# A change to a kernel

A Trainium2 kernel in Tile. Each change is traced through the code before it is run; then its result is given, and at the end why.

## The inputs

From the reference program:

~~~python
D_MODEL = 1024
BATCH = 1
SEQ = 256
DEPTH = 1
D_A = D_MODEL // 2
GMLP_GROUPS = 4
GMLP_CHUNK = 128
D_B = D_MODEL // 2
CONV_WIDTH = 31
HEAD_DIM = 64
N_HEADS = D_MODEL // 128
D_C = N_HEADS * HEAD_DIM
MOBA_BLOCK = 256
MOBA_TOPK = 3
Q_CHUNK = 128
N_BRANCH = 3
D_BRANCH = 512
W_IN_COLS = 3 * D_A + 3 * D_B + 4 * D_C + N_BRANCH * D_MODEL
ALPHA = (2 * DEPTH) ** 0.25
BETA = (8 * DEPTH) ** -0.25
LN_EPS = 1e-5
kernel_name = "hybrid_gmlp_conformer_moba_deepnorm"
_first_inputs = setup_inputs
_narrow_inputs = setup_inputs
_drawn_inputs = setup_inputs
def setup_inputs(seed: int = 0) -> dict:
    key = jax.random.key(seed)
    ks = jax.random.split(key, 16)
    f32 = jnp.float32
    cg_t = GMLP_CHUNK
    return {
        "x": jax.random.normal(ks[0], (BATCH, SEQ, D_MODEL), f32),
        "w_in": jax.random.normal(ks[1], (DEPTH, D_MODEL, W_IN_COLS), f32) * D_MODEL ** -0.5,
        "sg_w": jax.random.normal(ks[2], (DEPTH, GMLP_GROUPS, cg_t, cg_t), f32) * cg_t ** -0.5,
        "sg_b": 1.0 + 0.01 * jax.random.normal(ks[3], (DEPTH, GMLP_GROUPS, cg_t), f32),
        "v_ln_g": 1.0 + 0.02 * jax.random.normal(ks[4], (DEPTH, D_A), f32),
        "v_ln_b": 0.02 * jax.random.normal(ks[5], (DEPTH, D_A), f32),
        "conv_w": jax.random.normal(ks[6], (DEPTH, CONV_WIDTH, D_B), f32) * CONV_WIDTH ** -0.5,
        "conv_b": 0.02 * jax.random.normal(ks[7], (DEPTH, D_B), f32),
        "cv_ln_g": 1.0 + 0.02 * jax.random.normal(ks[8], (DEPTH, D_B), f32),
        "cv_ln_b": 0.02 * jax.random.normal(ks[9], (DEPTH, D_B), f32),
        "w_branch": jax.random.normal(ks[10], (DEPTH, N_BRANCH, D_BRANCH, D_MODEL), f32) * (D_BRANCH ** -0.5) * BETA,
        "w_out": jax.random.normal(ks[11], (DEPTH, D_MODEL, D_MODEL), f32) * (D_MODEL ** -0.5) * BETA,
        "ln_g": 1.0 + 0.02 * jax.random.normal(ks[12], (DEPTH, D_MODEL), f32),
        "ln_b": 0.02 * jax.random.normal(ks[13], (DEPTH, D_MODEL), f32),
    }
def setup_inputs(seed=0):
    import zlib
    import numpy as np
    out = dict(_first_inputs(seed))
    spreads = {}
    factors = {'sg_b': 8.0,
     'v_ln_g': 8.0,
     'v_ln_b': 8.0,
     'conv_b': 8.0,
     'cv_ln_g': 8.0,
     'cv_ln_b': 8.0,
     'ln_g': 2.886,
     'ln_b': 2.747}
    for name, (base, spread) in spreads.items():
        noise = np.random.default_rng([zlib.crc32(name.encode()), seed]).standard_normal(out[name].shape)
        drawn = base * np.exp(spread * noise) if base else spread * noise
        out[name] = jnp.asarray(drawn.astype(out[name].dtype))
    for name, factor in factors.items():
        out[name] = (out[name] * factor).astype(out[name].dtype)
    return out
def setup_inputs(seed=0):
    out = dict(_narrow_inputs(seed))
    wider = {'sg_b': 12.0,
     'v_ln_g': 9.47,
     'v_ln_b': 8.46,
     'cv_ln_g': 8.6,
     'cv_ln_b': 8.63,
     'ln_g': 3.24,
     'ln_b': 3.25}
    for name, times in wider.items():
        mean = out[name].mean()
        out[name] = (mean + times * (out[name] - mean)).astype(out[name].dtype)
    return out
def setup_inputs(seed=0):
    import zlib
    import numpy as np
    out = dict(_drawn_inputs(seed))
    spreads = {}
    factors = {}
    for name, (base, spread) in spreads.items():
        noise = np.random.default_rng([zlib.crc32(name.encode()), seed]).standard_normal(out[name].shape)
        drawn = base * np.exp(spread * noise) if base else spread * noise
        out[name] = jnp.asarray(drawn.astype(out[name].dtype))
    for name, factor in factors.items():
        out[name] = (out[name] * factor).astype(out[name].dtype)
    return out
~~~

## The kernel

This version passes the check below.

~~~python
from contextlib import ExitStack
import concourse.bass as bass
import concourse.tile as tile
from concourse import mybir
from concourse.masks import make_identity
from concourse._compat import with_exitstack
F32 = mybir.dt.float32
F32R = mybir.dt.float32r
BF16 = mybir.dt.bfloat16
AF = mybir.ActivationFunctionType
ALU = mybir.AluOpType
AX = mybir.AxisListType
P = 128
S = 256
D = 1024
KD = D // P
DA = 512
G = 4
H = 8
HD = 64
TAPS = 31
NCH = 4
EPS = 1e-5
ALPHA = 2.0 ** 0.25
BIG = 3.0e38
DIST = 384
WARM = 14
MIDDLE, LATE = slice(512, 704), slice(704, 1024)
CONV = 2
SPLITS = {2: 4, 3: 4, 38: 2, 39: 2, 40: 4, 41: 4}
A_U, A_V, A_G, B_VAL, B_GLU, B_G, C_Q, C_K, C_V, C_G, MERGE = [DA * i for i in range(11)]
PLAN = [
    ("tok", "a_v", A_V), ("ch", "b_glu", B_GLU), ("ch", "b_val", B_VAL), ("ch", "c_q", C_Q),
    ("ch", "c_k", C_K), ("tok", "c_v", C_V), ("tok", "a_u", A_U), ("tok", "a_g", A_G),
    ("ch", "c_g", C_G), ("ch", "b_g", B_G),
    ("tok", "m0a", MERGE), ("tok", "m0b", MERGE + 512), ("br", "br0", 0),
    ("tok", "m2a", MERGE + 2 * D), ("tok", "m2b", MERGE + 2 * D + 512), ("br", "br2", 2),
    ("tok", "m1a", MERGE + D), ("tok", "m1b", MERGE + D + 512), ("br", "br1", 1),
    ("out", "out", 0), ("out", "out", 512),
]
NW = 2 * len(PLAN)
def lay_out_weights(np, w_in, w_branch, w_out):
    parts = []
    for kind, _, c in PLAN:
        for half in range(2):
            if kind == "tok":
                a = w_in[512 * half:512 * (half + 1), c:c + 512].reshape(4, P, 1, 512)
            elif kind == "ch":
                a = w_in[:, c + 256 * half:c + 256 * (half + 1)].reshape(8, P, 2, P)
            elif kind == "br":
                a = w_branch[c][:, 512 * half:512 * (half + 1)].reshape(4, P, 1, 512)
            else:
                a = w_out[512 * half:512 * (half + 1), c:c + 512].reshape(4, P, 1, 512)
            parts.append(a.transpose(1, 2, 0, 3).reshape(P, 2048))
    return np.stack(parts)
@with_exitstack
def hybrid_kernel(ctx: ExitStack, tc: tile.TileContext, xt, x, wts, sgw, chan, rows, out):
    nc = tc.nc
    const = ctx.enter_context(tc.tile_pool(name="const", bufs=1))
    wp = ctx.enter_context(tc.tile_pool(name="wp", bufs=4))
    big = ctx.enter_context(tc.tile_pool(name="big", bufs=19))
    work = ctx.enter_context(tc.tile_pool(name="work", bufs=2))
    mm_ps = ctx.enter_context(tc.tile_pool(name="mm_ps", bufs=4, space=bass.MemoryType.PSUM))
    aux_ps = ctx.enter_context(tc.tile_pool(name="aux_ps", bufs=4, space=bass.MemoryType.PSUM))
    def one(shape, name, dt=F32):
        return const.tile(shape, dt, name=name)
    def four(shape, name, dt=F32):
        return big.tile([P, *shape], dt, name=name, tag="four")
    def steps(n, pieces):
        return [slice(n // pieces * i, n // pieces * (i + 1)) for i in range(pieces)]
    def split(hi, lo, src):
        nc.scalar.copy(hi, src)
        nc.vector.tensor_tensor(lo, src, hi.bitcast(F32), op=ALU.subtract)
    def mm3(o, s, m, start, stop):
        nc.tensor.matmul(o, s[0], m[0], start=start, stop=False)
        nc.tensor.matmul(o, s[0], m[1], start=False, stop=False)
        nc.tensor.matmul(o, s[1], m[0], start=False, stop=stop)
    xh = [four([4, S], f"xh{n}", F32R) for n in range(2)]
    xl = [four([4, S], f"xl{n}", F32R) for n in range(2)]
    raws, his, los = {}, {}, {}
    def load(i, pieces=1):
        raws[i] = wp.tile([P, 2048], F32, name="raw", bufs=3)
        for w in steps(2048, pieces):
            nc.sync.dma_start(raws[i][:, w], wts[i][:, w])
    def split_w(i, pieces=1):
        his[i] = wp.tile([P, 2048], F32R, name="hi")
        los[i] = wp.tile([P, 2048], F32R, name="lo")
        for w in steps(2048, pieces):
            split(his[i][:, w], los[i][:, w], raws[i][:, w])
    idle = one([P, S], "idle", BF16)
    nc.vector.memset(idle, 0.0)
    spare = aux_ps.tile([P, 512], F32, name="aux")
    for _ in range(WARM):
        nc.tensor.matmul(spare[:, 0:S], idle[:, 0:P], idle, start=True, stop=True)
    xr = [four([4, S], f"xr{n}") for n in range(2)]
    for i in range(2):
        raws[i] = wp.tile([P, 2048], F32, name="raw", bufs=3)
        his[i] = wp.tile([P, 2048], F32R, name="hi")
        los[i] = wp.tile([P, 2048], F32R, name="lo")
    for k in range(KD):
        q, kk = divmod(k, 4)
        w = slice(512 * kk, 512 * (kk + 1))
        nc.sync.dma_start(xr[q][:, kk], xt[:, k])
        for n in steps(512, 2 if k == 0 else 1):
            w = slice(512 * kk + n.start, 512 * kk + n.stop)
            nc.sync.dma_start(raws[q][:, w], wts[q][:, w])
    load(2, 2)
    for k in range(KD):
        q, kk = divmod(k, 4)
        w = slice(512 * kk, 512 * (kk + 1))
        with tc.manual_schedule(engines={mybir.EngineType.Activation, mybir.EngineType.DVE}):
            split(xh[q][:, kk], xl[q][:, kk], xr[q][:, kk])
            for n in steps(512, 2 if k == 0 else 1):
                w = slice(512 * kk + n.start, 512 * kk + n.stop)
                split(his[q][:, w], los[q][:, w], raws[q][:, w])
    load(3, 2)
    ident = one([P, P], "ident")
    make_identity(nc, ident)
    ch = one([P, NCH, TAPS + 4], "ch")
    sg_raw = one([P, G, P], "sg_raw")
    vec = four([2, DA], "vec")
    nc.sync.dma_start(vec.rearrange("p a d -> p (a d)"), rows[0:1024].partition_broadcast(P))
    vg, vb = vec[:, 0], vec[:, 1]
    nhalf = one([P, 2], "nhalf")
    nc.gpsimd.memset(nhalf, -0.5)
    ones = one([P, P], "ones")
    nc.gpsimd.memset(ones, 1.0 / DA)
    dist = one([P, DIST], "dist")
    nc.gpsimd.iota(dist[:, 0:P], pattern=[[-1, P]], base=0, channel_multiplier=1,
                   allow_small_or_imprecise_dtypes=True)
    nc.gpsimd.iota(dist[:, P:], pattern=[[-1, S]], base=P, channel_multiplier=1,
                   allow_small_or_imprecise_dtypes=True)
    nc.gpsimd.affine_select(out=dist[:, 0:P], in_=dist[:, 0:P], compare_op=ALU.is_ge, fill=BIG,
                            base=0, pattern=[[-1, P]], channel_multiplier=1)
    nc.gpsimd.affine_select(out=dist[:, P:], in_=dist[:, P:], compare_op=ALU.is_ge, fill=BIG,
                            base=P, pattern=[[-1, S]], channel_multiplier=1)
    glu = one([P, NCH, TAPS - 1 + S], "glu")
    nc.gpsimd.memset(glu[:, :, 0:TAPS - 1], 0.0)
    def more_loads():
        nc.sync.dma_start(ch, chan)
        nc.sync.dma_start(sg_raw, sgw)
        nc.gpsimd.affine_select(out=sg_raw, in_=sg_raw, compare_op=ALU.is_ge, fill=0.0, base=0,
                                pattern=[[0, G], [1, P]], channel_multiplier=-1)
    def rstd_of(var, name):
        n = var.shape[1]
        ve = work.tile([P, n], F32, name=name + "e")
        nc.vector.tensor_scalar(ve, var, EPS, None, op0=ALU.add)
        r = work.tile([P, n], F32, name=name)
        nc.gpsimd.tensor_tensor(r, ve, nhalf[:, 0:n], op=ALU.pow)
        return r
    def layer_norm_rows(dst, src, mean, rstd, g, b):
        nc.vector.scalar_tensor_tensor(dst, src, mean, g, op0=ALU.subtract, op1=ALU.mult)
        nc.vector.scalar_tensor_tensor(dst, dst, rstd, b, op0=ALU.mult, op1=ALU.add)
    def gemm_tok(i, cons, mid):
        pts = [mm_ps.tile([P, 512], F32, name="mm") for _ in range(2)]
        for k in range(KD):
            q, kk = divmod(k, 4)
            for n in steps(512, 2 if (i, k) == (0, 0) else 1):
                cols = slice(512 * kk + n.start, 512 * kk + n.stop)
                w = (his[i + q][:, cols], los[i + q][:, cols])
                for t in range(2):
                    mm3(pts[t][:, n], tuple(z[q][:, kk, P * t:P * (t + 1)] for z in (xh, xl)), w,
                        k == 0 and n.start == 0, k == KD - 1)
            if k == 3:
                mid()
        for t in range(2):
            cons(t, pts[t])
    def gemm_ch(i):
        pt = mm_ps.tile([P, 2, S], F32, name="mm")
        for c in range(2):
            for k in range(KD):
                cols = slice(P * (KD * c + k), P * (KD * c + k + 1))
                mm3(pt[:, c], (his[i][:, cols], los[i][:, cols]),
                    (xh[k // 4][:, k % 4], xl[k // 4][:, k % 4]), k == 0, k == KD - 1)
        return pt
    vn = four([2, DA], "vn")
    ya = four([2, DA], "ya")
    def use_a_v(t, pt):
        st = work.tile([P, 6], F32, name="st")
        nc.vector.bn_stats(st, pt)
        mv = work.tile([P, 2], F32, name="mv")
        nc.vector.bn_aggr(mv, st)
        r = rstd_of(mv[:, 1:2], "vr")
        layer_norm_rows(vn[:, t], pt, mv[:, 0:1], r, vg, vb)
    def spatial(t):
        pz = aux_ps.tile([P, G, P], F32, name="aux")
        for g in range(G):
            nc.tensor.matmul(pz[:, g], sg_raw[:, g], vn[:, t, P * g:P * (g + 1)], start=True, stop=True)
        nc.vector.tensor_tensor(ya[:, t].rearrange("p (g c) -> p g c", g=G), pz,
                                ch[:, :, TAPS + 3, None].to_broadcast([P, G, P]), op=ALU.add)
    sig = four([NCH, S], "sig")
    cv = four([NCH, S], "cv")
    def use_b_glu(h):
        def cons(pt):
            nc.scalar.activation(sig[:, 2 * h:2 * h + 2], pt, AF.Sigmoid)
        return cons
    def use_b_val(h):
        def cons(pt):
            nc.vector.tensor_tensor(glu[:, 2 * h:2 * h + 2, TAPS - 1:], pt, sig[:, 2 * h:2 * h + 2],
                                    op=ALU.mult)
        return cons
    def conv(j):
        for c in range(NCH):
            src = glu[:, c, j:j + S]
            w = ch[:, c, j:j + 1]
            if j == 0:
                nc.vector.tensor_scalar(cv[:, c], src, w, ch[:, c, TAPS:TAPS + 1], op0=ALU.mult,
                                        op1=ALU.add)
            else:
                nc.vector.scalar_tensor_tensor(cv[:, c], src, w, cv[:, c], op0=ALU.mult, op1=ALU.add)
    yh, yl = {}, {}
    gate_b, gate_c = four([NCH, S], "gate_b"), four([NCH, S], "gate_c")
    def new_y(n):
        yh[n], yl[n] = four([NCH, S], f"yh{n}", F32R), four([NCH, S], f"yl{n}", F32R)
    def over_channels(src, name):
        a = work.tile([P, 2, S], F32, name=name + "a", bufs=1)
        nc.gpsimd.tensor_tensor(a, src[:, 0:2], src[:, 2:4], op=ALU.add)
        b = work.tile([P, S], F32, name=name + "b", bufs=1)
        nc.gpsimd.tensor_tensor(b, a[:, 0], a[:, 1], op=ALU.add)
        return b
    sums = {}
    def conv_mean():
        sums[0] = over_channels(cv, "cs")
    def conv_centre():
        pm = aux_ps.tile([P, 512], F32, name="aux")
        nc.tensor.matmul(pm[:, 0:S], ones, sums[0], start=True, stop=True)
        nc.vector.tensor_tensor(cv, cv, pm[:, None, 0:S].to_broadcast([P, NCH, S]), op=ALU.subtract)
        sq = four([NCH, S], "sq")
        nc.scalar.activation(sq, cv, AF.Square)
        sums[1] = over_channels(sq, "cs")
    def conv_var():
        pv = aux_ps.tile([P, 512], F32, name="aux")
        for t in range(2):
            nc.tensor.matmul(pv[:, 2 * t:2 * t + 2], sums[1][:, P * t:P * (t + 1)], ones[:, 0:2],
                             start=True, stop=True)
        sums[2] = rstd_of(pv[:, 0:4:2], "br")
    def conv_scale():
        pr = aux_ps.tile([P, 512], F32, name="aux")
        for t in range(2):
            nc.tensor.transpose(pr[:, P * t:P * (t + 1)], sums[2][:, t:t + 1].to_broadcast([P, P]),
                                ident)
        nc.vector.tensor_tensor(cv, cv, pr[:, None, 0:S].to_broadcast([P, NCH, S]), op=ALU.mult)
    def conv_gate():
        for c in range(NCH):
            nc.scalar.activation(cv[:, c], cv[:, c], AF.Silu, bias=ch[:, c, TAPS + 2:TAPS + 3],
                                 scale=ch[:, c, TAPS + 1:TAPS + 2])
        y = four([NCH, S], "y1")
        nc.vector.tensor_tensor(y, cv, gate_b, op=ALU.mult)
        new_y(1)
        split(yh[1], yl[1], y)
    qs, kd = ([four([NCH, S], f"{n}{r}", F32R) for r in range(2)] for n in ("qs", "kd"))
    kl = four([NCH, S], "kl", F32R)
    own = (slice(0, HD), slice(HD, P))
    v = four([2, DA], "v")
    def use_q(h):
        def cons(pt):
            c = slice(2 * h, 2 * h + 2)
            for r in range(2):
                d, e = own[r], own[1 - r]
                nc.scalar.mul(qs[r][d, c], pt[d], HD ** -0.5)
                nc.vector.scalar_tensor_tensor(qs[r][e, c], pt[d], HD ** -0.5,
                                               qs[r][d, c].bitcast(F32), op0=ALU.mult,
                                               op1=ALU.subtract)
        return cons
    def use_k(h):
        def cons(pt):
            c = slice(2 * h, 2 * h + 2)
            for r in range(2):
                d, e = own[r], own[1 - r]
                split(kd[r][d, c], kl[d, c], pt[d])
                nc.scalar.copy(kd[r][e, c], pt[d])
        return cons
    def use_v(t, pt):
        nc.scalar.copy(v[:, t], pt)
    lg = [four([2, DIST], f"lg{j}") for j in range(H // 2)]
    nmax, tot, inv = (one([P, 2, H], n) for n in ("nmax", "tot", "inv"))
    parts = (slice(0, P), slice(P, DIST))
    def scores(j):
        pq = [aux_ps.tile([P, 512], F32, name="aux") for _ in range(2)]
        for r in range(2):
            d = own[r]
            for t in range(2):
                keys, ts = slice(0, P * (t + 1)), slice(P * t, P * (t + 1))
                nc.tensor.matmul(pq[r][:, parts[t]], qs[r][:, j, ts], kd[r][:, j, keys], start=True,
                                 stop=False)
                nc.tensor.matmul(pq[r][:, parts[t]], qs[r][d, j, ts], kl[d, j, keys], start=False,
                                 stop=True)
        for r in range(2):
            nc.vector.scalar_tensor_tensor(lg[j][:, r], dist, -(2.0 ** -(2 * j + r + 1.0)),
                                           pq[r][:, 0:DIST], op0=ALU.mult, op1=ALU.add)
    def softmax(j):
        hs = slice(2 * j, 2 * j + 2)
        for t in range(2):
            nc.vector.tensor_reduce(nmax[:, t, hs], lg[j][:, :, parts[t]], axis=AX.X, op=ALU.max,
                                    negate=True)
        for r in range(2):
            h = 2 * j + r
            for t in range(2):
                e = lg[j][:, r, parts[t]]
                nc.scalar.activation(e, e, AF.Exp, bias=nmax[:, t, h:h + 1],
                                     accum_out=tot[:, t, h:h + 1])
        nc.vector.reciprocal(inv[:, :, hs], tot[:, :, hs])
        for r in range(2):
            for t in range(2):
                e = lg[j][:, r, parts[t]]
                nc.scalar.mul(e, e, inv[:, t, 2 * j + r:2 * j + r + 1])
    att, turned = {}, {}
    def turn(j):
        for r in range(2):
            pt = aux_ps.tile([P, 512], F32, name="aux")
            for b in range(3):
                nc.tensor.transpose(pt[:, P * b:P * (b + 1)], lg[j][:, r, P * b:P * (b + 1)], ident)
            turned[r] = work.tile([P, DIST], F32, name="turned")
            nc.scalar.copy(turned[r], pt[:, 0:DIST])
    def values(j):
        if j % 2 == 0:
            att[j // 2] = aux_ps.tile([P, 2, S], F32, name="aux")
        for b, (keys, q) in enumerate(((0, slice(0, S)), (1, slice(P, S)))):
            for r in range(2):
                d = HD * (2 * j + r)
                w = turned[r][:, 0:S] if b == 0 else turned[r][:, S:]
                nc.tensor.matmul(att[j // 2][HD * r:HD * (r + 1), j % 2, q], v[:, keys, d:d + HD], w,
                                 start=b == 0, stop=b == 1)
        if j % 2 == 1:
            h = j // 2
            if h == 0:
                new_y(2)
            c = slice(2 * h, 2 * h + 2)
            y = work.tile([P, 2, S], F32, name="y")
            nc.vector.tensor_tensor(y, gate_c[:, c], att[h], op=ALU.mult)
            split(yh[2][:, c], yl[2][:, c], y)
    def use_a_u(t, pt):
        nc.vector.tensor_tensor(ya[:, t], ya[:, t], pt, op=ALU.mult)
    def use_a_g(t, pt):
        gate = work.tile([P, DA], F32, name="ga")
        nc.scalar.activation(gate, pt, AF.Silu)
        nc.vector.tensor_tensor(ya[:, t], ya[:, t], gate, op=ALU.mult)
    def turn_split(dst, t, src):
        pt = aux_ps.tile([P, NCH, P], F32, name="aux")
        for c in range(NCH):
            nc.tensor.transpose(pt[:, c], src[:, P * c:P * (c + 1)], ident)
        split(*(z[:, :, P * t:P * (t + 1)] for z in dst), pt)
    def turn_a(t):
        if t == 0:
            new_y(0)
        turn_split((yh[0], yl[0]), t, ya[:, t])
    def use_gate(gate):
        def for_half(h):
            return lambda pt: nc.scalar.activation(gate[:, 2 * h:2 * h + 2], pt, AF.Silu)
        return for_half
    gates, mixed, mth, mtl, xres, res = {}, {}, {}, {}, {}, {}
    def use_merge(n):
        def cons(t, pt):
            if t == 0:
                gates[n] = four([2, 512], "gate")
            nc.scalar.activation(gates[n][:, t], pt, AF.Sigmoid)
        return cons
    def branch(i, n):
        first, last = n == 0, n == 1
        for t in range(2):
            for half in range(2):
                pt = mm_ps.tile([P, 512], F32, name="mm")
                for c in range(NCH):
                    a = tuple(z[n][:, c, P * t:P * (t + 1)] for z in (yh, yl))
                    cols = slice(512 * c, 512 * (c + 1))
                    mm3(pt, a, (his[i + half][:, cols], los[i + half][:, cols]), c == 0, c == NCH - 1)
                if first and half == 0:
                    mixed[t] = four([D], f"mixed{t}")
                m, g = mixed[t][:, 512 * half:512 * (half + 1)], gates[half][:, t]
                if first:
                    nc.vector.tensor_tensor(m, g, pt, op=ALU.mult)
                else:
                    nc.vector.tensor_tensor(g, g, pt, op=ALU.mult)
                    nc.vector.tensor_tensor(m, m, g, op=ALU.add)
                if last and (t, half) != (0, 0):
                    turn_mixed(*((0, 0) if t == 0 else (half, 1 - half)))
    def turn_mixed(t, half):
        if t == 0:
            mth[half], mtl[half] = (four([NCH, S], f"mt{w}{half}", F32R) for w in "hl")
        turn_split((mth[half], mtl[half]), t, mixed[t][:, 512 * half:512 * (half + 1)])
    fin = one([P, 2, 4, 6], "fin")
    fvec = {}
    def late_loads():
        for t in range(2):
            xres[t] = four([D], f"xres{t}")
            nc.sync.dma_start(xres[t], x[P * t:P * (t + 1)])
        for n in range(2):
            fvec[n] = four([D], f"fvec{n}")
            r0 = 1024 + D * n
            nc.sync.dma_start(fvec[n], rows[r0:r0 + D].partition_broadcast(P))
    def out_part(i, t, c0, cols, n):
        pt = mm_ps.tile([P, 512], F32, name="mm")
        for k in range(KD):
            q, kk = divmod(k, 4)
            w0 = 512 * kk + c0 % 512
            w = (his[i + q][:, w0:w0 + cols], los[i + q][:, w0:w0 + cols])
            mm3(pt[:, 0:cols], tuple(z[q][:, kk, P * t:P * (t + 1)] for z in (mth, mtl)), w, k == 0,
                k == KD - 1)
        if c0 == 0:
            res[t] = four([D], f"res{t}")
        r = res[t][:, c0:c0 + cols]
        nc.vector.scalar_tensor_tensor(r, xres[t][:, c0:c0 + cols], ALPHA, pt[:, 0:cols],
                                       op0=ALU.mult, op1=ALU.add)
        nc.vector.bn_stats(fin[:, t, n], r)
    def finish(t, n):
        r = res[t]
        mv = work.tile([P, 2], F32, name="mv")
        nc.vector.bn_aggr(mv, fin[:, t, 0:n].rearrange("p a b -> p (a b)"))
        mean, rs = mv[:, 0:1], rstd_of(mv[:, 1:2], "vr")
        minus = work.tile([P, 1], F32, name="minus")
        nc.vector.tensor_scalar(minus, mean, -1.0, None, op0=ALU.mult)
        g, b = fvec[0], fvec[1]
        c = LATE
        nc.scalar.activation(r[:, c], r[:, c], AF.Identity, bias=minus)
        nc.gpsimd.tensor_tensor(r[:, c], r[:, c], g[:, c], op=ALU.mult)
        for c in (slice(0, MIDDLE.start), MIDDLE):
            nc.vector.scalar_tensor_tensor(r[:, c], r[:, c], mean, g[:, c], op0=ALU.subtract,
                                           op1=ALU.mult)
        c = MIDDLE
        nc.scalar.mul(r[:, c], r[:, c], rs)
        nc.gpsimd.tensor_tensor(r[:, c], r[:, c], b[:, c], op=ALU.add)
        for c in (slice(0, MIDDLE.start), LATE):
            nc.vector.scalar_tensor_tensor(r[:, c], r[:, c], rs, b[:, c], op0=ALU.mult, op1=ALU.add)
        nc.sync.dma_start(out[P * t:P * (t + 1), 0:MIDDLE.start], r[:, 0:MIDDLE.start])
        nc.scalar.dma_start(out[P * t:P * (t + 1), MIDDLE.start:], r[:, MIDDLE.start:])
    def output(i):
        out_part(i, 0, 0, 512, 0)
        turn_mixed(1, 1)
        out_part(i + 2, 0, 512, 512, 1)
        finish(0, 2)
        out_part(i, 1, 0, 512, 0)
        out_part(i + 2, 1, 512, 256, 1)
        out_part(i + 2, 1, 768, 256, 2)
        finish(1, 3)
    taps = iter(range(TAPS))
    def convs(n):
        for _, j in zip(range(n), taps):
            conv(j)
    def at(f, *args):
        return lambda: f(*args)
    AFTER = {
        "b_glu": ([more_loads], []),
        "b_val": ([at(spatial, 0)], [at(spatial, 1)]),
        "c_v": ([at(scores, 0), at(scores, 1), at(softmax, 0), at(softmax, 1)],
                [at(scores, 2), at(scores, 3), at(softmax, 2), at(softmax, 3)]),
        "a_g": ([], []),
        "c_g": ([at(turn, 0)], [at(turn_a, 0), at(values, 0), at(turn, 1)]),
        "b_g": ([at(turn_a, 1), at(values, 1), at(turn, 2)], [at(values, 2), at(turn, 3)]),
        "m0a": ([at(values, 3)], []),
        "m2a": ([conv_mean], []), "m2b": ([conv_centre], [conv_var]),
        "br2": ([], [conv_scale, conv_gate]),
        "m1b": ([], [late_loads]),
    }
    USE = {"a_v": use_a_v, "b_glu": use_b_glu, "b_val": use_b_val, "c_q": use_q, "c_k": use_k,
           "c_v": use_v, "a_u": use_a_u, "a_g": use_a_g, "c_g": use_gate(gate_c),
           "b_g": use_gate(gate_b)}
    def prefetch(i):
        if 3 < i + 3 < NW:
            load(i + 3)
        if i + 2 < NW:
            split_w(i + 2, SPLITS.get(i + 2, 1))
    for b, (kind, name, c) in enumerate(PLAN):
        i = 2 * b
        def after(half):
            for f in AFTER.get(name, ((), ()))[half]:
                f()
            if b >= 3:
                convs(CONV)
        if kind == "ch":
            for h in range(2):
                prefetch(i + h)
                USE[name](h)(gemm_ch(i + h))
                after(h)
        else:
            prefetch(i)
            prefetch(i + 1)
            if kind == "tok":
                gemm_tok(i, USE[name] if name in USE else use_merge("ab".index(name[2])), at(after, 0))
            elif kind == "br":
                branch(i, c)
            elif c:
                output(i - 2)
            after(1)
def kernel(**inputs):
    import numpy as _np
    import concourse.bacc as _bacc
    import concourse.tile as _tile
    from concourse import mybir as _mybir
    from concourse.bass_utils import run_bass_kernel_spmd as _run
    a = {k: _np.asarray(v) for k, v in inputs.items()}
    x = a["x"].reshape(S, D)
    chan = _np.concatenate([a["conv_w"][0], a["conv_b"], a["cv_ln_g"], a["cv_ln_b"],
                            a["sg_b"].reshape(1, DA)], axis=0)
    arrays = {
        "xt": x.T.reshape(KD, P, S).transpose(1, 0, 2),
        "x": x,
        "wts": lay_out_weights(_np, a["w_in"][0], a["w_branch"][0], a["w_out"][0]),
        "sgw": a["sg_w"][0].transpose(2, 0, 1),
        "chan": chan.reshape(TAPS + 4, NCH, P).transpose(2, 1, 0),
        "rows": _np.concatenate([a["v_ln_g"][0], a["v_ln_b"][0], a["ln_g"][0], a["ln_b"][0]]),
    }
    arrays = {f"in_{k}_dram": _np.ascontiguousarray(v) for k, v in arrays.items()}
    nc = _bacc.Bacc("TRN2", target_bir_lowering=False, num_devices=1)
    args = [nc.dram_tensor(k, v.shape, _mybir.dt.from_np(v.dtype), kind="ExternalInput").ap()
            for k, v in arrays.items()]
    out = nc.dram_tensor("out_0_dram", (S, D), F32, kind="ExternalOutput").ap()
    with _tile.TileContext(nc, schedule_with_timeline_sim=True) as tc:
        hybrid_kernel(tc, *args, out)
    r = _run(nc, [arrays], core_ids=[0])
    return r.results[0]["out_0_dram"].reshape(1, S, D)
~~~

## The check

Each version is built for the chip and then run in the instruction-level simulator with its race detector on. The run must end, and the outputs must be finite and agree with the reference within bounds. A version can fail by a data race, a semaphore race, a deadlock, NaN or inf, wrong values, a read of memory that it has not written, or a refusal by the build. The simulator fills memory that was never written with NaN and refuses most reads of bytes that still belong to an earlier tile. Tile gives a tile its slot at its first write; tiles of one tag take their slots in the order in which the code first writes them, while other ready work may be reordered; a deadlock over slots is found when the kernel is built.

## Change 1, to the kernel above

~~~diff
--- before.py
+++ after.py
@@ -30,8 +30,8 @@
 SPLITS = {2: 4, 3: 4, 38: 2, 39: 2, 40: 4, 41: 4}
 A_U, A_V, A_G, B_VAL, B_GLU, B_G, C_Q, C_K, C_V, C_G, MERGE = [DA * i for i in range(11)]
 PLAN = [
-    ("tok", "a_v", A_V), ("ch", "b_glu", B_GLU), ("ch", "b_val", B_VAL), ("ch", "c_q", C_Q),
-    ("ch", "c_k", C_K), ("tok", "c_v", C_V), ("tok", "a_u", A_U), ("tok", "a_g", A_G),
+    ("tok", "a_v", A_V), ("ch", "c_q", C_Q), ("ch", "c_k", C_K), ("ch", "b_glu", B_GLU),
+    ("ch", "b_val", B_VAL), ("tok", "c_v", C_V), ("tok", "a_u", A_U), ("tok", "a_g", A_G),
     ("ch", "c_g", C_G), ("ch", "b_g", B_G),
     ("tok", "m0a", MERGE), ("tok", "m0b", MERGE + 512), ("br", "br0", 0),
     ("tok", "m2a", MERGE + 2 * D), ("tok", "m2b", MERGE + 2 * D + 512), ("br", "br2", 2),
@@ -439,10 +439,10 @@
     def at(f, *args):
         return lambda: f(*args)
     AFTER = {
-        "b_glu": ([more_loads], []),
-        "b_val": ([at(spatial, 0)], [at(spatial, 1)]),
-        "c_v": ([at(scores, 0), at(scores, 1), at(softmax, 0), at(softmax, 1)],
-                [at(scores, 2), at(scores, 3), at(softmax, 2), at(softmax, 3)]),
+        "c_q": ([more_loads], []),
+        "b_glu": ([], [at(scores, 0), at(scores, 1), at(softmax, 0), at(softmax, 1)]),
+        "b_val": ([at(scores, 2), at(scores, 3), at(softmax, 2), at(softmax, 3)], []),
+        "c_v": ([at(spatial, 0)], [at(spatial, 1)]),
         "a_g": ([], []),
         "c_g": ([at(turn, 0)], [at(turn_a, 0), at(values, 0), at(turn, 1)]),
         "b_g": ([at(turn_a, 1), at(values, 1), at(turn, 2)], [at(values, 2), at(turn, 3)]),
@@ -464,7 +464,7 @@
         def after(half):
             for f in AFTER.get(name, ((), ()))[half]:
                 f()
-            if b >= 3:
+            if b >= 4:
                 convs(CONV)
         if kind == "ch":
             for h in range(2):
~~~

### Trace

1. The diff, hunk by hunk.
 - `PLAN`: after `a_v` the blocks now run `c_q`, `c_k`, `b_glu`, `b_val`, then `c_v`. The indices are a_v 0, c_q 1, c_k 2, b_glu 3, b_val 4, c_v 5. This touches the order of `wts`, the first writes of tag "four", and the PSUM tags "mm" and "aux".
 - `AFTER`: `more_loads` moves to `c_q`. The scores and softmaxes move to `b_glu` half 1 and `b_val` half 0. `spatial` moves to `c_v`. This touches `ch`, `sg_raw`, `lg`, `nmax`, `tot`, `inv`, `ya` and the "aux" banks.
 - `after`: the gate goes from `b >= 3` to `b >= 4`. This touches `cv`, `glu`, `ch` and the `taps` iterator.

2. Does the weight layout still match the blocks? `lay_out_weights` walks `for kind, _, c in PLAN` and appends two halves per entry, and the kernel uses `i = 2 * b` from the same list. Tile 2 is now half 0 of `c_q`, which has kind "ch" as `b_glu` had, so its shape [P, 2048] and its [c, k, 128] ordering agree with `gemm_ch`. `load(2, 2)` and `load(3, 2)` name indices only. The layout follows the list.

3. Are the scores' operands complete when `scores(0)` is issued? `use_q(h)` writes `qs[r][d, c]` and `qs[r][e, c]` for c = 0:2 and then 2:4, over both partition halves. `use_k(h)` writes `kd[r][d, c]`, `kl[d, c]` and `kd[r][e, c]` in the same way. Both blocks (b = 1, 2) end before `b_glu` half 1 (b = 3). `scores(0)` reads chunk j = 0 and `scores(3)` reads chunk 3, all written. `dist` is produced by `iota` and `affine_select` before any block. In `lg[j]`, columns 0:384 for r = 0, 1 are filled by one op per r before `softmax(j)`. Nothing is missing here.

4. Is `spatial` still fed? It reads `sg_raw`, written by `more_loads` at `c_q` half 0, and `vn`, written by `use_a_v`. It also reads `ch[:, :, TAPS + 3, None]`, loaded by that same `more_loads`. `ya` is first written at `c_v`, and `use_a_u` at b = 6 reads it later, so the writer precedes the reader.

5. Can slots of "four" (19) run out in the new order? First writes go xr0, xr1, xh0, xl0, xh1, xl1, vec, vn, giving 8.
 - `xr` ends with the splits and `vec` ends with `a_v`, so five remain live.
 - qs0 and qs1 make 7. kd0, kl and kd1 make 10. sig makes 11.
 - lg0 and lg1 make 13, and lg2 and lg3 make at most 15.
 - The last score releases qs, kd and kl before cv is written, so cv makes 11, and `sig` goes after `b_val`. v and ya follow.
 The peak of at most 15 stays under 19, and slow releases could only delay a write, because the earlier releases depend only on earlier work. No slot cycle appears.

6. PSUM tags: "aux" has four buffers. `scores(j)` takes two and each is released by its `scalar_tensor_tensor`. `spatial` takes one, released by the add into `ya`. No tile waits for a later one of its own tag.

7. Do all 31 taps run before `conv_mean` at `m2a` half 0 (b = 13)? With the gate at 4, blocks 4 to 11 call `after` twice, giving 16 calls of 2 taps, or 32. Block 12 (`br0`) calls `after(1)` only, for 2 more. The 34 available cover the 31.

8. What does the first `convs(CONV)` read? The gate `b >= 4` first opens at b = 4, which is `b_val` itself. The "ch" loop is `prefetch(i + h)`, `USE[name](h)(gemm_ch(i + h))`, `after(h)`. The first trip, h = 0, runs `use_b_val(0)`, which writes `glu[:, 0:2, TAPS - 1:]`, that is channels 0 and 1 in columns 30 to 285. Then `after(0)` runs scores 2 and 3 and softmaxes 2 and 3, and then `convs(2)`, that is `conv(0)` and `conv(1)`.

9. `conv` loops `for c in range(NCH)`, which is c = 0, 1, 2, 3, with `src = glu[:, c, j:j + S]`. At j = 0 and c = 2 it reads columns 0 to 255 of channel 2. Who has written those? `nc.gpsimd.memset(glu[:, :, 0:TAPS - 1], 0.0)` covers columns 0 to 29 of every channel. Columns 30 to 255 of channels 2 and 3 are written only by `use_b_val(1)`, on the next trip, h = 1. So 226 columns per partition have no writer before this read. At j = 1 the read is columns 1 to 256, with columns 30 to 256 unwritten.

10. Could reordering save it? The read stands before the write in the code, so the dependence recorded is write-after-read: the h = 1 write of `glu[:, 2:4, 30:]` is held behind `conv(0)` and `conv(1)`. Reordering cannot put the write first. In the earlier order the gate `b >= 3` opened at `c_q`, one block after `b_val`, which is why that order was sound. The gate moved by one while `b_val` moved by two.

11. What do those bytes hold? `glu` comes from `one(...)` in pool `const` with `bufs=1` under its own name, so no earlier tile had the slot. The bytes were never written, and the simulator has them as NaN. If no check refused a read, the product with `w` and the add would put NaN in `cv[:, 2]` and `cv[:, 3]`, and later taps would accumulate onto it. `conv_centre` would then carry it through the `ones` matmul into all channels, so even then it could not stay hidden.

12. Weighing. Weight layout, scores, spatial, slots, banks and tap count all close. The fault in steps 8 to 11 is certain on every schedule: `conv(0)` on channels 2 and 3 reads `glu` before `use_b_val(1)` writes it. It is met first as a read of never-written memory. The same event could be reported as the NaN it yields, so E is the neighbouring letter. The forecast is a failure at `conv(0)`, c = 2.

Verdict before the run: it reads memory that it has not written, or goes out of bounds (chance of passing: 3 in 100).

### Result

The version read memory that it had not written, or went out of bounds.

~~~text
RuntimeError: Attempt to read data for sbuf tensor glu_205 (id: 28) accessed memory that's partially uninitialized
~~~

## Trying a fix

Step 9 found this fault: the message's `glu_205` is `glu`, partially uninitialized because channels 2 and 3 lack columns 30 onward before `use_b_val(1)`. The gate must open after `b_val` half 1; opening at block 5 leaves only 30 taps before `conv_mean`.

~~~diff
--- before.py
+++ after.py
@@ -465,5 +465,5 @@
             for f in AFTER.get(name, ((), ()))[half]:
                 f()
-            if b >= 4:
+            if (b, half) >= (4, 1):
                 convs(CONV)
         if kind == "ch":
~~~

The first taps now follow both `use_b_val` calls, so every column of `glu` has a writer before `conv(0)`. The count is one call in block 4, 14 in blocks 5 to 11 and one in block 12: 16 calls of 2, or 32 for 31 taps before `conv_mean`. The margin is one tap. Slots stay under 19, as `cv` only starts later. A fault in the moved scores or `spatial` that the first error hid remains possible but unlikely. Chance of passing: 94 in 100.

The patched version passed the check.

The pass confirms that `(b, half) >= (4, 1)` cures the read and that the moved blocks, scores and `spatial` build and agree with the reference; it was not run on a chip. The block order stays. Given up are the two taps of `b_val` half 0, where they could not run soundly. The count of 30 taps for opening at block 5 rests on the code alone.

## Why change 1 failed

The rule, from the order of the code and from the message, is that the writer of bytes must stand before their reader; a read that stands first holds the write back. Before the change, both halves of `b_val` ended one block before the gate opened, and that distance alone protected the taps.

On a chip (not run) taps 0 and 1 would use leftover bytes for channels 2 and 3, so the result would be harmed.

The trace in hindsight. Steps 8 to 10 decided it, and they hold: the gate opens inside `b_val`, `conv` takes all four channels, and the write is traced after the read. The recounts agree: 226 unwritten columns at tap 0, 34 taps available before `conv_mean` in the failing version against 32 in the patched version, 16 slots of "four" at the `cv` write. The failing version was built and reached the simulator, so its order of slots gave no deadlock; beyond that its run settled only the fault in `glu`. The patched version keeps the block order and all buffer counts and passes, which bears out the conclusions of steps 5 and 6 on slots and PSUM tags. Step 5's reason about slow releases was argued rather than counted.

To carry over. When blocks are reordered around a gate on the block index, recount at which half-block the gate first opens, and check that every channel the gated code reads was written before it. If the gate moves later, recount the calls left before the consumer.
